# A change to a kernel

A Trainium2 kernel in raw Bass. Each change is traced through the code before it is run; then its result is given, and at the end why.

## The inputs

From the reference program:

~~~python
D_MODEL = 1024
BATCH = 1
SEQ = 512
DEPTH = 1
CHUNK = 64
Q_BLOCK = 128
CONV_DIM = D_MODEL // 2
CONV_WIDTH = 3
N_HEADS = 8
NOPE_DIM = 64
ROPE_DIM = 32
V_DIM = 64
Q_LORA = 384
KV_LORA = 256
ROPE_THETA = 10000.0
D_FF = 2816
PLE_DIM = 256
EPS = 1e-6
QK_DIM = NOPE_DIM + ROPE_DIM
SPLIT_SIZES = (CONV_DIM, CONV_DIM, CONV_DIM, Q_LORA, KV_LORA, ROPE_DIM, D_MODEL, D_MODEL)
N_IN = CONV_DIM * 3 + Q_LORA + KV_LORA + ROPE_DIM + 2 * D_MODEL
DEPTH_2 = 2
N_MIXERS = 3
EXPAND = 2
D_INNER = EXPAND * D_MODEL
GLA_HEADS = 4
GLA_DK = D_MODEL // GLA_HEADS
GLA_DV = D_INNER // GLA_HEADS
GLA_RANK = 16
GLA_GATE_NORM = 16.0
GLA_CHUNK = 64
DSA_HEADS = 16
DSA_HEAD_DIM = D_INNER // DSA_HEADS
IDX_HEADS = 8
IDX_DIM = 64
TOPK_MAX = 256
ATTN_SCALE = DSA_HEAD_DIM ** -0.5
INDEX_SCALE = (IDX_HEADS ** -0.5) * (IDX_DIM ** -0.5)
CONV_WIDTH_2 = 31
ROPE_THETA_2 = 500000.0
DSA_ROT_DIM = DSA_HEAD_DIM // 4
IDX_ROT_DIM = IDX_DIM // 4
ALPHA = (2 * DEPTH_2) ** 0.25
NORM_EPS = 1e-5
def setup_inputs(seed=0):
    out = dict(first_inputs(seed))
    for name, value in second_inputs(seed + 1).items():
        if name != "x":
            out[name + "_2"] = value
    return out
def setup_inputs(seed=0):
    import zlib
    import numpy as np
    out = dict(_drawn_inputs(seed))
    spreads = {}
    factors = {'g_q_lat': 8.0,
     'g_kv_lat': 7.359,
     'b_ffn_conv': 7.149,
     'gla_b_a_2': 7.194,
     'gla_gn_g_2': 8.0}
    for name, (base, spread) in spreads.items():
        noise = np.random.default_rng([zlib.crc32(name.encode()), seed]).standard_normal(out[name].shape)
        drawn = base * np.exp(spread * noise) if base else spread * noise
        out[name] = __import__('jax').numpy.asarray(drawn.astype(out[name].dtype))
    for name, factor in factors.items():
        out[name] = (out[name] * factor).astype(out[name].dtype)
    return out
~~~

## The kernel

This version passes the check below. Parts that the changes do not touch are left out, as marked.

~~~python
import numpy as np
from contextlib import ExitStack
import concourse.bass as bass
from concourse import mybir
F32 = mybir.dt.float32
F32R = mybir.dt.float32r
I32 = mybir.dt.int32
U32 = mybir.dt.uint32
ACT = mybir.ActivationFunctionType
ALU = mybir.AluOpType
P = 128
T = 512
QT = T // P
D = 1024
KD = D // P
# ... lines 16 to 20 left out
JF = DFF // P
# ... lines 22 to 27 left out
GH, GDK, GDV, GRANK = 4, 256, 512, 16
# ... lines 29 to 45 left out
U0 = {}
_n = 0
for _name, _count in STAGES:
    U0[_name] = _n
# ... lines 50 to 52 left out
RAW = 4
SLOTS = 2
# ... lines 55 to 125 left out
    def __init__(self, sem, names, n=1):
        self.sem, self.names, self.n = sem, names, n
# ... lines 128 to 131 left out
    def at(self, name, i=0):
        return i * self.per + (self.credit + self.names.index(name) + 1)
    def done(self, ins, name):
        assert self.names[self.next] == name, (self.names[self.next], name)
        self.next = (self.next + 1) % self.per
        ins.then_inc(self.sem, 1)
# ... lines 138 to 143 left out
def build(nc, ins, out):
    ctx = ExitStack()
    with ctx:
# ... lines 147 to 151 left out
        w_hi = sb("w_hi", [P, SLOTS, 8, P], F32R)
        w_lo = sb("w_lo", [P, SLOTS, 8, P], F32R)
        op_hi = sb("op_hi", [P, KD, T], F32R)
        op_lo = sb("op_lo", [P, KD, T], F32R)
# ... lines 156 to 158 left out
        ebuf = eb[:, 0:8, :]
# ... lines 160 to 167 left out
        ps = [ctx.enter_context(nc.psum_tensor(f"bank{b}", [P, T], F32)) for b in range(8)]
        def const(name):
            width = dict(CONST_COLS)[name]
            return cst[:, C0[name]:C0[name] + width]
# ... lines 172 to 175 left out
        def pair(at, n, x=r2):
# ... lines 177 to 195 left out
        ga_hi, ga_lo = pair(22, 5)
# ... lines 197 to 234 left out
        split_ready = sem("split_ready")
        unit_done = sem("unit_done")
# ... lines 237 to 243 left out
        S = {}
        def stage(name, n, act, dve, pe):
            S[name] = {"act": Steps(sem(f"act_{name}"), act, n), "dve": Steps(sem(f"dve_{name}"), dve, n),
                       "pe": Steps(sem(f"pe_{name}"), pe, n)}
        M8 = range(KD)
        stage("start", 1,
              [f"{a}{m}" for m in M8 for a in ("hi", "sq")] + ["sqrt", "sin", "abs"],
              [f"{a}{m}" for m in M8 for a in ("lo", "acc") if (a, m) != ("acc", 0)]
# ... lines 252 to 254 left out
        stage("lat", 1,
# ... lines 256 to 260 left out
        stage("attn", 1,
# ... lines 262 to 265 left out
        stage("mix", KD // 2,
              sum([[f"sa{x}", f"sb{x}", f"hi{x}"] for x in "ab"], []),
              sum([[f"{a}{x}" for a in ("ga", "gb", "ma", "mb", "mx", "lo")] for x in "ab"], []), [])
        stage("wo", 1, ["ph0", "ph1"] + [f"{a}{m}" for m in range(KD - 1) for a in ("f", "sq")] + [f"sq{KD - 1}", f"f{KD - 1}"],
              ["pl0", "pl1"] + [f"v{m}" for m in range(1, KD - 1)], [])
        stage("res1", 1, ["e0", "sqrt", "e1", "hi0", "e2", "e3", "hi1"]
# ... lines 272 to 274 left out
              ["e0", "sum", "e1", "root", "e2"] + [f"r{m}" for m in M8] + ["row2"])
        for half in (0, 1):
            stage(f"up{half}", HJ, ["g0", "ge", "v0", "hi"],
                  ["g", "g1", "g2", "v", "v1", "v2", "pr", "lo"], [])
            if half == 0:
                stage("rope", 1, ["sin", "abs", "cos", "ph0", "ph1"],
                      ["pos", "ang0", "ang1", "turn", "whole", "red1", "red2", "red3", "clip", "quarter", "sin0", "sin1", "pl0", "pl1"], [])
                stage("down0", 2, [f"f{m}" for m in range(4)], [], [])
            else:
                stage("down1", 1, [f"sq{m}" for m in M8],
                      ["f0", "f1", "v1"] + [f"{a}{m}" for m in range(2, KD - 2) for a in "fv"] + [f"f{KD - 2}", f"v{KD - 2}", f"f{KD - 1}"], [])
        def res_pairs(first, later):
            return [x for m in range(0, KD, 2) for x in [f"{a}{m + n}" for n in range(2) for a in first] + [f"{later}{m}", f"{later}{m + 1}"]]
        stage("res2", 1, ["e4", "sqrt", "e5", "hi0", "e6", "e7", "hi1", "k0", "k1"] + res_pairs(["hi"], "k")[4:],
              ["rs"] + res_pairs(["sc", "h"], "lo"), ["e4", "sum", "e5", "root", "e6"])
        stage("ple1", 1, ["g0", "g1", "sq0", "g2", "sq1", "g3", "sq2", "sq3"] + [f"{a}{m}" for m in range(4, KD) for a in ("g", "sq")],
# ... lines 291 to 298 stand in the diff
            return gla_names(p, f"x{b}kt", f"h{b}kt", *[f"x{b}s{j}" for j in range(QT)])
        def gla_queries_act(b, p):
            return gla_names(p, f"h{b}ks", *[f"x{b}j{j}" for j in range(QT)])
        def gla_scan_dve(b, p):
            return gla_names(p, f"s64{b}", f"sgl{b}", f"ne{b}", f"po{b}")
        def gla_queries_dve(b, p):
            return gla_names(p, *[f"m{b}j{j}" for j in range(QT)])
        def gla_gated(p):
            return gla_names(p, *[f"z{b}" for b in GLA_BLOCKS])
        VH, VL = [f"vh{t}" for t in range(QT)], [f"vl{t}" for t in range(QT)]
# ... lines 309 to 316 stand in the diff
            first, inner, last, n = p == 0, 0 < p < GH - 1, p == GH - 1, p + 1
            gla_act += gla_names(p, "ath") + gla_names(n, *["k1c"] * first)
            gla_act += gla_names(n, *["q0c"] * inner, "h0qt") + gla_names(n, "x0kt", *["k0c"] * inner) + gla_keys_act(0, n)[1:]
            gla_act += gla_names(n, *["q1c"] * inner) + gla_queries_act(0, n) + gla_names(n, *["k1c"] * (not first), "h0qj")
            gla_act += gla_names(p, *["z3", "z0"] * last, *[f"osq{b}" for b in GLA_BLOCKS])
            gla_act += gla_names(n, *["x1qt", "x1kt"] * inner) + gla_names(p, *["z3", "z0"] * inner, "osqrt", "oh0", "oh3")
            gla_act += gla_names(p, *["z1", "z2"] * (not first), "oh1", "oh2")
            gla_act += gla_names(n, *(VH + ["x1qt", "h1qt", "x1kt"]) * first, *["h1qt"] * (not first)) + gla_keys_act(1, n)[1:] + gla_queries_act(1, n)
            gla_act += gla_names(n, *VH * (not first), "h1qj") + gla_names(n + 1, "x0qt")
            gla_dve += gla_names(p, *[f"ad{j}" for j in range(QT)], *[f"{a}{j}" for j in range(QT) for a in ("ac", "ao")][:-1], "atl")
            gla_dve += gla_names(n, "m0qt", "l0qt", "m0kt", "l0kt", "m0ks", "l0ks") + gla_queries_dve(0, n) + gla_names(n, "l0qj")
            gla_dve += gla_names(p, *[f"oacc{b}" for b in GLA_BLOCKS]) + gla_scan_dve(1, n) * (not first) + gla_names(n, *["m1qt"] * (not first))
            gla_dve += gla_names(p, "on3", "on0", *["on1", "on2"] * first, "ors", "oz0", "oz3", "ol0", "ol3", *["on1"] * (not first), "oz1",
                                 *["on2"] * (not first), "oz2", "ol1", "ol2")
            if first:
                gla_dve += gla_names(n, *VL) + gla_scan_dve(1, n) + gla_names(n, "m1qt", "l1qt", "m1kt") + gla_names(p, "y0")
                gla_dve += gla_names(n, "l1kt", "m1ks") + gla_names(p, "y1") + gla_names(n, "l1ks") + gla_names(p, "y2") + gla_queries_dve(1, n)
                gla_dve += gla_names(p, "y3") + gla_names(n, "l1qj") + gla_names(p, "y4", "y5") + gla_scan_dve(0, n + 1) + gla_names(p, "y6", "y7")
            elif inner:
                gla_dve += gla_names(n, "l1qt", "m1kt", "l1kt", "m1ks", "l1ks") + gla_queries_dve(1, n) + gla_names(n, "vl0", "vl1", "vl2")
                gla_dve += gla_names(p, "y0") + gla_names(n, "l1qj") + gla_names(p, "y1") + gla_names(n, "vl3") + gla_names(p, "y2")
                gla_dve += gla_scan_dve(0, n + 1) + gla_names(p, "y3", *["y4", "y5", "y6", "y7"] * (n < GH - 1))
            else:
                gla_dve += gla_names(p - 1, "y4", "y5", "y6", "y7")
            OUT, Y = [f"o{b}" for b in GLA_BLOCKS], [f"y{m}" for m in M8 if m % 2 == 0]
            gla_pe += gla_names(p, *OUT, "osum")
            if first:
                gla_pe += gla_names(n, "A0") + gla_names(p, *Y) + gla_names(n, "A1")
            elif inner:
                gla_pe += gla_names(n, "A0") + gla_names(p, *Y[:4 if n < GH - 1 else 2]) + gla_names(n, "A1")
            else:
                gla_pe += gla_names(p - 1, *Y[2:])
        stage("gla", 1, gla_act, gla_dve, gla_pe)
        def ln_stage(name):
            stage(name, 1, ["ph0", "ph1", "s2n"] + [f"sq{m}" for m in M8] + [f"e{m}" for m in range(4)] + ["sqrt", "e4", "e5", "hi0", "e6", "hi1", "e7", "h0", "h1"]
# ... lines 352 to 354 left out
                  + [x for m in M8 for x in [f"lo{m}"] + ([f"a{m + 2}", f"b{m + 2}"] if m < KD - 2 else [])],
                  ["y0", "y2", "row", "part", "y4", "y6", "e0", "e1", "total", "e2", "squares", "e4", "e5", "mean", "root", "e6"])
        def ple_stage(name, t):
            first = ["g0", "g1", "hi0", "g2", "hi1", "t0", "g3", "hi2", "t1", "hi3", "t2", "t3"]
            late = [x for m in range(4, KD) for x in (f"g{m}", f"hi{m}", f"t{m}")]
            if t:
                stage(name, 1, first + late,
                      [x for m in range(4) for x in [f"e{m}"] + ([f"lo{m - 1}"] if m else []) + [f"h{m}"]] + ["lo3"]
                      + [x for m in range(4, KD) for x in (f"e{m}", f"h{m}", f"lo{m}")], [])
            else:
                stage(name, 1, [f"g{m}" for m in M8], [f"{a}{m}" for m in M8 for a in ("e", "h")], [])
        ln_stage("ln1")
# ... lines 367 to 379 left out
        stage("idx", 1, idx_act, idx_dve + ["ca2", "ca3"]
# ... lines 381 to 427 left out
        def _(sp):
            def load(u, r):
                sp.dma_start(raw[:, r, :], ins["weights"][bass.ds(u, 1)].rearrange("a p n -> (a p) n")).then_inc(landed[r], 16)
            def load_attn(name, r):
                if name[0] != "V":
                    n = int(name[1:])
                    load_from(U0["attn"] + n + (NH if name[0] == "c" else 0), r)
# ... lines 435 to 439 left out
            def load_dsa(u, name, r):
                n = int(name[1:].partition("c")[0])
                u0 = U0["dsa"] - 2
                if name[0] == "z":
                    load_from(u0 + n, r)
                elif name[0] == "p":
                    load_from(u0 + n + (DH if n < DH // 2 + 2 else DH + KD), r)
# ... lines 447 to 452 left out
            def load_from(u, r):
                sp.dma_start(raw[:, r, :], ins["weights"][u]).then_inc(landed[r], 16)
            n = LOADS
            load_from(0, 0)
# ... lines 457 to 459 left out
            load_from(1, 1)
# ... lines 461 to 463 left out
            for u in range(2, RAW):
                load_from(u, u)
            for i, name in enumerate(("positions", "positions_2")):
                sp.dma_start(rope_cos[:, i].bitcast(I32), ins[name].broadcast_to([P, T])).then_inc(pos_in, 16)
            def load_gla(name, r):
# ... lines 469 to 472 left out
                load_from(U0["gla"] - 2 + 16 * p + at, r)
# ... lines 474 to 476 left out
            gla_first, gla_rounds = U0["gla"] // RAW, U0["ln1"] // RAW
            for u in range(RAW, first * RAW):
                sp.wait_ge(split_ready, u - RAW + 1)
                if u < U0["attn"]:
                    load_from(u, u % RAW)
                elif u < U0["mix"]:
                    load_attn(ATTN_UNITS[u - U0["attn"]], u % RAW)
                elif u < U0["mix"] + 6:
                    load_from(U0["mix"] - 2 + first_columns[u - U0["mix"]], u % RAW)
                else:
                    load_from(u - 2, u % RAW)
            def load_rounds(first, rounds, ahead=2):
                with sp.Fori(first, rounds) as k:
                    for r in range(RAW):
                        sp.wait_ge(split_ready, k * RAW + (r - RAW + 1))
                        load(k * RAW + (r - ahead), r)
# ... lines 493 to 504 stand in the diff
            load_rounds(gla_rounds, rounds)
            for u in range(rounds * RAW, n):
                sp.wait_ge(split_ready, u - RAW + 1)
                if U0["dsa"] <= u < U0["ln2"]:
                    load_dsa(u, DSA_UNITS[u - U0["dsa"]], u % RAW)
                else:
                    load_from(u - 2, u % RAW)
            end = S[ORDER[-1]]
            for m in M8:
# ... lines 514 to 519 left out
        def _(pool):
# ... lines 521 to 524 left out
            def split(u, r, free, w=8 * P):
                s = r % SLOTS
                if free:
                    pool.wait_ge(unit_done, u - (SLOTS - 1))
                hi = w_hi[:, s].rearrange("p k n -> p (k n)")[:, 0:w]
                lo = w_lo[:, s].rearrange("p k n -> p (k n)")[:, 0:w]
# ... lines 531 to 533 left out
                pool.tensor_tensor(lo, raw[:, r, 0:w], hi.bitcast(F32), ALU.subtract).then_inc(split_ready, 1)
            first, rounds = -(-U0["mix"] // RAW), LOADS // RAW
            for u in range(first * RAW):
# ... lines 537 to 540 left out
                else:
                    pool.wait_ge(landed[r], 16 * (u // RAW + 1 - missing(u)))
                    split(u, r, u >= SLOTS, 5 * P if u in heads else 8 * P)
# ... lines 544 to 551 left out
        def _(pe):
            def split_mm(o, ah, al, bh, bl, start, stop, skip=False):
                pe.matmul(o, ah, bh, start=start, stop=False, skip_group_check=skip)
                pe.matmul(o, ah, bl, start=False, stop=False, skip_group_check=skip)
                return pe.matmul(o, al, bh, start=False, stop=stop, skip_group_check=skip)
            def blocks(o, s, kbs, xh, xl, stop=True, start=True):
                for n, (kb, k) in enumerate(kbs):
                    mm = split_mm(o, w_hi[:, s, kb], w_lo[:, s, kb], xh[:, k], xl[:, k],
                                  start and n == 0, stop and n == len(kbs) - 1)
                return mm
            def unit(u, parity, bank, xh=op_hi, xl=op_lo):
                pe.wait_ge(split_ready, u + 1)
                blocks(ps[bank][:, :], parity, [(k, k) for k in range(8)], xh, xl).then_inc(unit_done, 1)
# ... lines 565 to 576 left out
            def blockwise(u0, before, units=range(4)):
                d = S[before]["dve"]
                for c in units:
                    pe.wait_ge(split_ready, u0 + c + 1)
# ... lines 581 to 595 left out
            pe.wait_ge(split_ready, u + 5)
# ... lines 597 to 599 left out
            blocks(ps[5][:, :], 0, [(k, k) for k in range(6, KD)], op_hi, op_lo, start=False).then_inc(unit_done, 1)
            pe.wait_ge(d.sem, d.at("rs_q"))
            z.done(row(ps[7], ln_column(3)), "root_q")
            pe.wait_ge(split_ready, u + 6)
# ... lines 604 to 609 left out
            blocks(ps[6][:, :], 1, [(k, k) for k in range(6, KD)], op_hi, op_lo, start=False).then_inc(unit_done, 1)
            lat_d = d
            a, d, z = enter(pe, "pe", "attn", ())
            def conv_unit(n, first, end):
# ... lines 614 to 617 left out
                if first == 0:
                    pe.wait_ge(split_ready, u + 1)
# ... lines 620 to 625 left out
            def mix_gate(n, first, end):
                u = U0["mix"] + n
                if first == 0:
                    pe.wait_ge(split_ready, u + 1)
# ... lines 630 to 636 left out
            def mla_query(n):
# ... lines 638 to 640 left out
                pe.wait_ge(split_ready, u + 1)
# ... lines 642 to 644 left out
            def mla_key(n):
# ... lines 646 to 648 left out
                blocks(ps[0][:, :], attn_unit(f"h{n}") % 2, [(3 + k, k) for k in range(2)], kvn_hi, kvn_lo).then_inc(unit_done, 1)
# ... lines 650 to 686 left out
            for k in range(2):
                u = attn_unit(f"V{k}")
                pe.wait_ge(split_ready, u + 1)
# ... lines 690 to 736 left out
            def mix_out(u, s, m):
                pe.wait_ge(split_ready, u + 1)
                blocks(ps[4 * m + 2][:, :], s, [(k, k) for k in range(4)], ya_hi, ya_lo)
                blocks(ps[4 * m + 3][:, :], s, [(4 + k, k) for k in range(4)], ob_hi, ob_lo).then_inc(unit_done, 1)
# ... lines 741 to 762 left out
            for m in range(KD):
                u = U0["wo"] + m
                pe.wait_ge(split_ready, u + 1)
# ... lines 766 to 769 left out
                else:
                    blocks(ps[0][:, :], u % 2, [(k, k) for k in range(KD - 1)], mix_hi, mix_lo, stop=False)
                    pe.wait_ge(mix_d.sem, mix_d.at("lob", mix_last))
                    blocks(ps[0][:, :], u % 2, [(KD - 1, KD - 1)], mix_hi, mix_lo, start=False).then_inc(unit_done, 1)
# ... lines 774 to 781 left out
            a, d, z = enter(pe, "pe", "res1", (), drained=False)
            pe.wait_ge(split_ready, U0["res1"] + 1)
# ... lines 784 to 802 left out
            for c in range(4):
                s = (u + c) % 2
                pe.wait_ge(split_ready, u + c + 1)
# ... lines 806 to 822 left out
            pe.wait_ge(split_ready, u + 1)
            pe.wait_ge(a.sem, a.at(f"sq{KD - 2}"))
            blocks(ps[4][:, :], u % 2, [(k, k) for k in range(3)], op_hi, op_lo, stop=False)
            pe.wait_ge(d.sem, d.at("rs2"))
            z.done(row(ps[6], ln_column(3)), "row2")
            blocks(ps[4][:, :], u % 2, [(k, k) for k in range(3, KD)], op_hi, op_lo, start=False).then_inc(unit_done, 1)
            res1_a = a
            for half in (0, 1):
# ... lines 831 to 833 left out
                if half:
                    for n in range(2):
                        unit(u + n, (u + n) % 2, 4 + n)
                    with pe.Fori(0, (HJ - 1) // 2) as i:
                        for e in range(2):
                            blk = i * 2 + (1 + e)
                            for n, x in enumerate("gv"):
                                pe.wait_ge(d.sem, d.at("pr" if x == "g" else "lo", blk - 2))
                                unit(blk * 2 + (u + n), (u + n) % 2, (4 if e else 6) + n)
                else:
                    pe.wait_ge(res1_a.sem, res1_a.at("sqrt2"))
                    unit(u + 5, (u + 5) % 2, 5)
                    pe.wait_ge(res1_a.sem, res1_a.at("row2"))
                    for n in range(2):
                        unit(u + 6 + n, (u + n) % 2, 6 + n)
                    for blk in range(4, HJ):
                        for n, x in enumerate("gv"):
                            pe.wait_ge(d.sem, d.at("pr" if x == "g" else "lo", blk - 4))
                            unit(u + 2 * blk + n, (u + n) % 2, blk % 4 * 2 + n)
# ... lines 853 to 856 left out
                pe.wait_ge(up_d.sem, up_d.at("lo", HJ - 2))
                a, d, z = enter(pe, "pe", name, ())
                if half == 0:
                    with pe.Fori(0, 2) as i:
                        for m2 in range(2):
# ... lines 862 to 864 left out
                            for v in range(3):
                                c = 3 * m2 + v
                                pe.wait_ge(split_ready, i * 6 + (U0[name] + c + 1))
                                for kb in range(8):
# ... lines 869 to 873 left out
                                        pe.wait_ge(up_d.sem, up_d.at("lo", HJ - 1))
                                    s = (U0[name] + c) % 2
                                    mm = split_mm(ps[2 * m2 + m][:, :], w_hi[:, s, kb], w_lo[:, s, kb],
# ... lines 877 to 880 left out
                else:
                    for g in range(KD // 2):
# ... lines 883 to 885 left out
                        for v in range(3):
                            u = U0[name] + 3 * g + v
                            pe.wait_ge(split_ready, u + 1)
                            for kb in range(min(8, 2 * HJ - 8 * v)):
                                m, k = divmod(8 * v + kb, HJ)
                                if g == 0 and m == 0 and k == HJ - 1:
                                    pe.wait_ge(up_d.sem, up_d.at("lo", HJ - 1))
# ... lines 893 to 900 stand in the diff
                        k = 2 * c + kk
                        pe.wait_ge(a.sem, a.at(f"hi{k}"))
                        for m in range(4):
                            if k == 0 and m >= 2 and embedded:
                                pe.wait_ge(a.sem, a.at(f"e{4 + m}"))
                            pe.matmul(ps[m][:, :], w_hi[:, s, 4 * kk + m], op_hi[:, k], start=k == 0, stop=False)
                            pe.matmul(ps[m][:, :], w_lo[:, s, 4 * kk + m], op_hi[:, k], start=False, stop=False)
                        pe.wait_ge(d.sem, d.at(f"lo{k}"))
                        for m in range(4):
                            mm = pe.matmul(ps[m][:, :], w_hi[:, s, 4 * kk + m], op_lo[:, k], start=False, stop=k == KD - 1)
                    mm.then_inc(unit_done, 1)
            down_a, down_d = a, d
            a, d, z = enter(pe, "pe", "res2", (), drained=False)
            pe.wait_ge(split_ready, U0["res2"] + 1)
# ... lines 915 to 917 left out
            ple_part("res2", 4, 2, p_hi, p_lo)
# ... lines 919 to 921 left out
            ple_part("res2", 5, 3, p_hi, p_lo)
            pe.wait_ge(d.sem, d.at("rs"))
            z.done(row(ps[6], ln_column(4)), "root")
            for m in (2, 3):
                pe.wait_ge(a.sem, a.at(f"e{m + 2}"))
                ple_part("res2", m + 4, m, p_hi, p_lo)
            enter(pe, "pe", "ple1", ())
            res_blockwise(U0["ple1"], a, d, True)
            for m in range(4, KD):
                if m in (4, 7):
                    pe.wait_ge(a.sem, a.at("k6" if m == 4 else "k7"))
                unit(U0["ple1"] + m, m % 2, m)
# ... lines 934 to 940 left out
                    mm = pe.matmul(ps[4][:, t:t + 1], x[:, t * P:(t + 1) * P], ones[:, 0:1], start=n == 0 and t == 0, stop=n == 1,
                                   skip_group_check=True)
            z.done(mm, "sum")
            pe.wait_ge(d.sem, d.at("rs"))
            z.done(row(ps[5], ln_column(4)), "root")
# ... lines 946 to 959 stand in the diff
                    mm.then_inc(unit_done, 1)
            qt_h, kt_h, ks_h = ga_hi[:, 0], ga_hi[:, 1], ga_hi[:, 2]
            qt_l, kt_l, ks_l = ga_lo[:, 0], ga_lo[:, 1], ga_lo[:, 2]
            qj_h, qj_l = ga_hi[:, 3:5].rearrange("p k t -> p (k t)"), ga_lo[:, 3:5].rearrange("p k t -> p (k t)")
            ath, atl = at_hi.rearrange("p k t -> p (k t)"), at_lo.rearrange("p k t -> p (k t)")
            gla_d = d
            a, d, z = enter(pe, "pe", "gla", ())
            def gla_gate(b, p):
                if p == 0:
                    pe.wait_ge(gla_d.sem, gla_d.at(f"mn{4 + (3, 0, 1, 2).index(b)}"))
# ... lines 970 to 979 left out
                unit(u, u % 2, bank)
            def gla_values(c, p):
                u = gla_unit(f"v{c}_{p}")
                pe.wait_ge(split_ready, u + 1)
                for t in range(QT):
# ... lines 985 to 989 left out
                    for kk in range(2):
                        k = 2 * c + kk
                        wh = w_hi[:, u % 2, 4 * kk:4 * kk + 4].rearrange("p k n -> p (k n)")
                        wl = w_lo[:, u % 2, 4 * kk:4 * kk + 4].rearrange("p k n -> p (k n)")
                        mm = split_mm(ps[t][:, :], op_hi[:, k, t * P:(t + 1) * P], op_lo[:, k, t * P:(t + 1) * P],
                                      wh, wl, k == 0, k == KD - 1)
                mm.then_inc(unit_done, 1)
            def gla_query_key(x, p):
# ... lines 998 to 1003 left out
                unit(u, u % 2, b)
# ... lines 1005 to 1035 left out
            def gla_project(p, first=0, end=KD):
                oh, ol = gla_gated_out(p)
                name = "" if p == GH - 1 else f"_{p}"
                stage = S["ln1" if p == GH - 1 else "gla"]
                yd, yz = stage["dve"], stage["pe"]
                for m in range(first, end):
# ... lines 1042 to 1044 left out
                    if m % 2 == 0:
                        pe.wait_ge(split_ready, u + 1)
# ... lines 1047 to 1073 left out
            def ln_rows(name):
                a, d, z = S[name]["act"], S[name]["dve"], S[name]["pe"]
                def project(m):
                    c = m // 4
                    if m % 4 == 0:
                        pe.wait_ge(split_ready, U0[name] + c + 1)
# ... lines 1080 to 1108 left out
            def ln_blockwise(u0, name):
                a, d = S[name]["act"], S[name]["dve"]
                for c in range(4):
                    s = (u0 + c) % 2
                    pe.wait_ge(split_ready, u0 + c + 1)
# ... lines 1114 to 1170 left out
            enter(pe, "pe", "ln1", (), drained=False)
# ... lines 1172 to 1184 left out
            def index_part(n, first, end):
                if first == 0:
                    pe.wait_ge(split_ready, u + n + 1)
# ... lines 1188 to 1200 left out
            pe.wait_ge(split_ready, u + 7)
            blocks(ps[2][:, :], (u + 6) % 2, [(k, k) for k in range(KD)], x2_hi, x2_lo).then_inc(unit_done, 1)
            c = u + 7
            pe.wait_ge(split_ready, c + 1)
# ... lines 1205 to 1207 left out
            def index_gate(n, first, end):
                if first == 0:
                    pe.wait_ge(split_ready, dsa_unit(f"z{n}") + 1)
# ... lines 1211 to 1240 left out
            def dsa_projection(n, first, end):
                if first == 0:
                    pe.wait_ge(split_ready, dsa_unit(f"p{n}") + 1)
# ... lines 1244 to 1285 left out
            def dsa_out(pair, c, first=0, end=8):
                u = dsa_unit(f"P{pair}c{c}")
                if first == 0:
                    pe.wait_ge(split_ready, u + 1)
# ... lines 1290 to 1360 left out
        def _(act):
            def hi(steps, name, o, i_):
                steps.done(act.activation(o, i_, ACT.Copy), name)
# ... lines 1364 to 1571 left out
            for half in (0, 1):
                name = f"up{half}"
                a, d, z = enter(act, "act", name)
                def ffn_block(i, banks):
                    for n, x in enumerate("gv"):
# ... lines 1577 to 1580 left out
                        a.done(act.activation(fx[:, 5 + n, :], ps[banks + n][:, :], ACT.Identity, bias=gcol("b_ffn_conv", blk),
                                              scale=gcol("conv_ffn_w", blk + 4 * JF)), f"{x}0")
                        if n == 0:
                            act.wait_ge(d.sem, d.at("g2", i))
# ... lines 1585 to 1615 left out
                else:
                    load_roots()
                    for m in M8:
# ... lines 1619 to 1622 left out
            def res_root(bank):
                act.wait_ge(z.sem, z.at("sum"))
                a.done(act.activation(ln_column(4), ps[bank][:, 0:QT], ACT.Sqrt, bias=const("eps"), scale=1.0 / D), "sqrt")
            def res_high(m, tile):
                act.wait_ge(d.sem, d.at(f"h{m}"))
                hi(a, f"hi{m}", op_hi[:, m], tile(m))
# ... lines 1629 to 1631 left out
            a, d, z = enter(act, "act", "res2", ())
            proj_out("res2", 4, 2)
            res_root(5)
            proj_out("res2", 5, 3)
            res_high(0, res_tile)
            proj_out("res2", 6, 2)
            proj_out("res2", 7, 3)
# ... lines 1639 to 1650 left out
            def ple1_square(m):
# ... lines 1652 to 1654 left out
                a.done(act.activation(sqs(m), ebuf[:, m], ACT.Square), f"sq{m}")
# ... lines 1656 to 1667 left out
            def res3_scaled(m):
                act.wait_ge(d.sem, d.at(f"lo{m}"))
                a.done(act.activation(fbuf[:, m], last_tile(m), ACT.Copy, scale=ALPHA), f"t{m}")
            a, d, z = enter(act, "act", "res3", ())
            res_root(4)
            for m in range(0, KD, 2):
                res_high(m, last_tile)
                res_high(m + 1, last_tile)
                res3_scaled(m)
# ... lines 1677 to 1699 stand in the diff
            gsq = sweep((2, 0))
            inv = 1.0 / GATE_NORM
            a, d, z = enter(act, "act", "gla", ())
            def gla_copy_out(n, p):
                if p >= GH:
                    return
                c = QK.index(n)
                act.wait_ge(unit_done, gla_unit(f"{n}_{p}") + 1)
                act.wait_ge(d.sem, d.at(f"m{n[1]}{'j3' if n[0] == 'q' else 'ks'}_{p - 1}"))
                a.done(act.activation(h[:, c], ps[(3, 1, 0, 2)[c]][:, :], ACT.Copy, scale=GDK ** -0.5 if c < 2 else 1.0), f"{n}c_{p}")
# ... lines 1710 to 1717 left out
            def gla_query_decay(b, p):
# ... lines 1719 to 1721 left out
                a.done(act.activation(ex[:, 0:T], g64, ACT.Exp, scale=inv), f"x{b}qt_{p}")
            def gla_query_high(b, p):
# ... lines 1724 to 1730 left out
                hi(a, f"h{b}qt_{p}", ga_hi[:, 0], tm[:, 0:T])
            def gla_key_decay(b, p):
# ... lines 1733 to 1735 left out
                a.done(act.activation(ex[:, 0:T], g64, ACT.Exp, scale=-inv), f"x{b}kt_{p}")
            def gla_key_high(b, p):
# ... lines 1738 to 1740 left out
                hi(a, f"h{b}kt_{p}", ga_hi[:, 1], tm[:, 0:T])
                for j in range(QT):
                    t = slice(j * P, (j + 1) * P)
                    a.done(act.activation(ex[:, t], gl[:, t], ACT.Exp, scale=-inv, bias=st[:, 8 * b + 4 + j:8 * b + 5 + j]), f"x{b}s{j}_{p}")
            def gla_state_high(b, p):
# ... lines 1746 to 1748 left out
                hi(a, f"h{b}ks_{p}", ga_hi[:, 2], tm[:, 0:T])
                for j in range(QT):
                    q0, n = q_span(j)
                    a.done(act.activation(ex[:, q0:q0 + n], gl[:, T - n:T], ACT.Exp, scale=inv, bias=st[:, 8 * b + j:8 * b + j + 1]), f"x{b}j{j}_{p}")
            def gla_across_high(b, p):
# ... lines 1754 to 1756 left out
                hi(a, f"h{b}qj_{p}", ga_hi[:, 3:5].rearrange("p k t -> p (k t)"), tm)
# ... lines 1758 to 2031 left out
        def _(dve):
            def lo(steps, name, o, src, high):
                steps.done(dve.tensor_tensor(o, src, high.bitcast(F32), ALU.subtract), name)
# ... lines 2035 to 2040 left out
            def sync(steps, name, i=0):
                dve.wait_ge(steps.sem, steps.at(name, i))
            def at(tile, i):
                return tile[:, bass.ds(i, 1), :].rearrange("p a t -> p (a t)")
# ... lines 2045 to 2388 left out
            def res_low(m, tile):
                sync(a, f"hi{m}")
                lo(d, f"lo{m}", op_lo[:, m], tile(m), op_hi[:, m])
            a, d, z = enter(dve, "dve", "res2", ())
# ... lines 2393 to 2401 left out
            def ple1_gated(m):
                sync(a, f"g{m}")
                mul(d, f"e{m}", ebuf[:, m], ps[m][:, :], ebuf[:, m])
# ... lines 2405 to 2424 left out
            for m in range(0, KD, 2):
                res_sum(m, ebuf, "g_ple_post", ps[5][:, :], last_tile, "t")
                res_sum(m + 1, ebuf, "g_ple_post", ps[5][:, :], last_tile, "t")
                res_low(m, last_tile)
                res_low(m + 1, last_tile)
            a, d, z = enter(dve, "dve", "gla_a")
# ... lines 2431 to 2438 stand in the diff
            gate_a, gate_d = a, d
            g64, gl = fx[:, 3, :], fx[:, 4, :]
            ex, tm = fx[:, 5:7, :].rearrange("p k t -> p (k t)"), fx[:, 7:9, :].rearrange("p k t -> p (k t)")
            atf = fx[:, 9:12, :].rearrange("p k t -> p (k t)")
            gsq = sweep((2, 0))
            a, d, z = enter(dve, "dve", "gla", ())
            def gla_log_gate(m):
                sync(gate_a, f"ln{m}")
                sync(gate_d, f"mn{m}")
                d.done(dve.tensor_tensor(ebuf[:, m], gate_low(m), ebuf[:, m], ALU.subtract), f"g{m}_0")
            def gla_scans(b, p):
                if p >= GH:
                    return
                g = ebuf[:, 2 * p + b]
# ... lines 2453 to 2457 left out
                d.done(dve.tensor_tensor_scan(g64, const("reset"), g, 0.0, ALU.mult, ALU.add), f"s64{b}_{p}")
                d.done(dve.tensor_tensor_scan(gl, const("ones"), g, 0.0, ALU.mult, ALU.add), f"sgl{b}_{p}")
# ... lines 2460 to 2463 left out
            def gla_decayed(b, n, p):
# ... lines 2465 to 2476 left out
                mul(d, f"m{b}{name}_{p}", tm[:, 0:T], h[:, b if n == 0 else 2 + b], ex[:, 0:T])
            def gla_decayed_low(b, n, p):
# ... lines 2479 to 2482 left out
                lo(d, f"l{b}{name}_{p}", ga_lo[:, n], tm[:, 0:T], ga_hi[:, n])
            def gla_across(b, p):
# ... lines 2485 to 2487 left out
                for j in range(QT):
                    q0, n = q_span(j)
                    sync(a, f"x{b}j{j}_{p}")
                    mul(d, f"m{b}j{j}_{p}", tm[:, q0:q0 + n], h[:, b, T - n:T], ex[:, q0:q0 + n])
            def gla_across_low(b, p):
# ... lines 2493 to 2495 left out
                lo(d, f"l{b}qj_{p}", ga_lo[:, 3:5].rearrange("p k t -> p (k t)"), tm, ga_hi[:, 3:5].rearrange("p k t -> p (k t)"))
# ... lines 2497 to 2499 left out
            def gla_weights(p):
                sync(z, f"A1_{p}")
                dve.sem_inc(dve_held, 1)
                for j in range(QT):
# ... lines 2504 to 2506 left out
                    d.done(dve.copy_predicated(atf[:, o:o + P], const("tri").bitcast(U32), ps[4][:, j * P:(j + 1) * P]), f"ad{j}_{p}")
# ... lines 2508 to 2540 left out
                if m % 2 == 0:
                    sync(z, f"y{m}_{p}")
                else:
                    dve.wait_ge(unit_done, gla_unit(f"y{m // 2}_{p}") + 1)
                add(d, f"y{m}_{p}", fbuf[:, m], fbuf[:, m], ps[(7, 0, 1, 2)[m % 4]][:, :])
# ... lines 2546 to 2564 stand in the diff
            for t in range(QT):
                gla_value_low(t, 0)
            gla_decayed_low(1, 0, 0)
            gla_decayed(1, 1, 0)
            gla_decayed_low(1, 1, 0)
            gla_decayed(1, 2, 0)
# ... lines 2571 to 2840 left out
            def dsa_mask(q, n):
                sync(z, f"s{q}_{n}")
                bias = fx[:, 3 + q, 0:P * (q + 1)] if q else const("causal")[:, T - P:T]
# ... lines 2844 to 2907 left out
        at = 0
# ... lines 2909 to 2917 left out
        for at, c, n in pieces:
# ... lines 2919 to 3046 left out
def arrays_of(a):
    def columns(x):
# ... lines 3049 to 3065 left out
~~~

## The check

Each version is built for the chip and then run in the instruction-level simulator with its race detector on. The run must end, and the outputs must be finite and agree with the reference within bounds. A version can fail by a data race, a semaphore race, a deadlock, NaN or inf, wrong values, a read of memory that it has not written, or a refusal by the build. The simulator fills memory that was never written with NaN and refuses most reads of bytes that still belong to an earlier tile.

## Change 1, to the kernel above

~~~diff
--- before.py
+++ after.py
@@ -291,8 +291,10 @@
               ["e0", "e1", "e2", "v1", "e3", "v2", "v3"] + [f"{a}{m}" for m in range(4, KD - 1) for a in "ev"] + [f"e{KD - 1}"], [])
         stage("res3", 1, ["sqrt"] + res_pairs(["hi"], "t"), ["rs"] + res_pairs(["sc", "h"], "lo"), ["sum", "root"])
         QK = ["q0", "q1", "k0", "k1"]
-        stage("gla_a", 1, QK + ["ah"] + [f"{a}{m}" for a in ("ab", "ex", "ln") for m in M8],
-              ["zero_at", "al"] + [f"mn{m}" for m in M8], [f"a{m}" for m in range(KD - 1)])
+        rank_rows = 96
+        gla_low_unit, gla_up_unit = U0["gla_a"] + 3, U0["gla_a"] + 5
+        stage("gla_a", 1, ["ah0", "ah1"] + QK + [f"ab{m}" for m in M8] + ["ex0", "ex1", "ln0", "ln1"] + [f"{a}{m}" for a in ("ex", "ln") for m in range(2, KD)],
+              ["zero_at", "al", "w_lo", "w_hi"] + [f"mn{m}" for m in M8], [f"a{m}" for m in range(KD - 1)])
         def gla_names(p, *names):
             return [f"{x}_{p}" for x in names if 0 <= p < GH]
         def gla_keys_act(b, p):
@@ -309,8 +311,8 @@
         gla_act = (gla_names(0, "x0qt", "h0qt") + gla_keys_act(0, 0) + gla_queries_act(0, 0) + gla_gated(0)
                    + gla_names(0, "h0qj", "x1qt", "x1kt", *VH, "h1qt") + gla_keys_act(1, 0)[1:] + gla_names(1, "q0c")
                    + gla_queries_act(1, 0) + gla_names(1, "k0c") + gla_names(0, "h1qj") + gla_names(1, "q1c", "x0qt"))
-        gla_dve = (gla_names(0, "g0", "g1") + gla_scan_dve(0, 0) + gla_names(0, "g2", "m0qt", "g3", "l0qt", "m0kt", "g4", "l0kt", "g5", "m0ks", "g6", "l0ks")
-                   + gla_queries_dve(0, 0) + gla_names(0, "g7", "l0qj") + gla_scan_dve(1, 0) + gla_names(0, "m1qt", *VL, "l1qt", "m1kt", "l1kt", "m1ks", "l1ks")
+        gla_dve = (gla_names(0, "g0", "g1") + gla_scan_dve(0, 0) + gla_names(0, *[f"g{m}" for m in range(2, KD)], "m0qt", "l0qt", "m0kt", "l0kt", "m0ks", "l0ks")
+                   + gla_queries_dve(0, 0) + gla_names(0, "l0qj") + gla_scan_dve(1, 0) + gla_names(0, "m1qt", *VL, "l1qt", "m1kt", "l1kt", "m1ks", "l1ks")
                    + gla_queries_dve(1, 0) + gla_names(0, "l1qj") + gla_scan_dve(0, 1))
         gla_pe = gla_names(0, "A0", "A1")
         for p in range(GH):
@@ -493,12 +495,15 @@
             def load_round(k):
                 for u in range(k * RAW, (k + 1) * RAW):
                     sp.wait_ge(split_ready, u - RAW + 1)
-                    load_from(U0["res1"] - 1 if u == U0["res2"] else u - 1 if U0["up0"] <= u < U0["res2"] else u - 2, u % RAW)
+                    load_from(U0["res1"] - 1 if u == U0["res2"] else u - 1 if u in (*range(U0["up0"], U0["res2"]), gla_low_unit) else u - 3 if u == gla_low_unit + 1 else u - 2, u % RAW)
             load_rounds(first, U0["up0"] // RAW)
             load_round(U0["up0"] // RAW)
             load_rounds(U0["up0"] // RAW + 1, U0["res2"] // RAW, 1)
             load_round(U0["res2"] // RAW)
-            load_rounds(U0["res2"] // RAW + 1, gla_first)
+            low_round = gla_low_unit // RAW
+            load_rounds(U0["res2"] // RAW + 1, low_round)
+            for k in range(low_round, gla_first):
+                load_round(k)
             for u in range(gla_first * RAW, gla_rounds * RAW):
                 sp.wait_ge(split_ready, u - RAW + 1)
                 load_gla(GLA_UNITS[u - U0["gla"]], u % RAW)
@@ -893,8 +898,8 @@
                                 mm = split_mm(ps[(2 * g + m) % 4][:, :], w_hi[:, u % 2, kb], w_lo[:, u % 2, kb],
                                               f_hi[:, k], f_lo[:, k], k == 0, k == HJ - 1)
                             mm.then_inc(unit_done, 1)
-            def res_blockwise(u, a, d, embedded):
-                for c in range(4):
+            def res_blockwise(u, a, d, embedded, columns=range(4)):
+                for c in columns:
                     s = (u + c) % 2
                     pe.wait_ge(split_ready, u + c + 1)
                     for kk in range(2):
@@ -946,14 +951,17 @@
             res3_a, res3_d = a, d
             a, d, z = enter(pe, "pe", "gla_a", ())
             u = U0["gla_a"]
-            res_blockwise(u, res3_a, res3_d, False)
-            unit(u + 4, 0, 4)
-            pe.wait_ge(d.sem, d.at("al"))
-            pe.wait_ge(split_ready, u + 6)
+            res_blockwise(u, res3_a, res3_d, False, range(3))
+            pe.wait_ge(split_ready, u + 4)
+            blocks(ps[4][:, :], (u + 3) % 2, [(k, k) for k in range(KD - 2)], op_hi, op_lo, stop=False)
+            pe.wait_ge(res3_d.sem, res3_d.at(f"lo{KD - 1}"))
+            blocks(ps[4][:, :], (u + 3) % 2, [(k, k) for k in range(KD - 2, KD)], op_hi, op_lo, start=False).then_inc(unit_done, 1)
+            res_blockwise(u + 1, res3_a, res3_d, False, range(3, 4))
+            pe.wait_ge(d.sem, d.at("w_hi"))
             for m in range(KD):
                 if m >= 4:
                     pe.wait_ge(d.sem, d.at(f"mn{m - 4}"))
-                mm = blocks(ps[4 + (m + 1) % 4][:, :], 1, [(m, 0)], ga_hi, ga_lo)
+                mm = pe.matmul(ps[4 + (m + 1) % 4][:, :], w_hi[0:rank_rows, (u + 5) % 2, m], ga_hi[0:rank_rows, 0], start=True, stop=True)
                 if m < KD - 1:
                     z.done(mm, f"a{m}")
                 else:
@@ -1677,23 +1685,25 @@
                 res3_scaled(m + 1)
             a, d, z = enter(act, "act", "gla_a")
             load_p(ins["p_2"][0:2])
-            act.wait_ge(unit_done, U0["gla_a"] + 4)
+            act.wait_ge(unit_done, gla_low_unit + 1)
+            for n in range(2):
+                hi(a, f"ah{n}", ga_hi[32 * n:32 * n + 32, 0], ps[4][0:32, :])
+            act.wait_ge(unit_done, U0["gla_a"] + 5)
             for c, n in enumerate(QK):
                 a.done(act.activation(h[:, c], ps[c][:, :], ACT.Copy, scale=GDK ** -0.5 if c < 2 else 1.0), n)
-            act.wait_ge(unit_done, U0["gla_a"] + 5)
-            hi(a, "ah", ga_hi[:, 0], ps[4][:, :])
             for m in M8:
                 if m < KD - 1:
                     act.wait_ge(z.sem, z.at(f"a{m}"))
                 else:
                     act.wait_ge(unit_done, U0["gla_a"] + 6)
                 a.done(act.activation(ebuf[:, m], ps[4 + (m + 1) % 4][:, :], ACT.Abs, bias=gcol("gla_b_a_2", m)), f"ab{m}")
-            for m in M8:
-                act.wait_ge(a.sem, a.at(f"ab{m}"))
-                a.done(act.activation(ebuf[:, m], ebuf[:, m], ACT.Exp, scale=-1.0), f"ex{m}")
-            for m in M8:
-                act.wait_ge(a.sem, a.at(f"ex{m}"))
-                a.done(act.activation(ebuf[:, m], ebuf[:, m], ACT.Ln, bias=const("one")), f"ln{m}")
+            for some in (range(2), range(2, KD)):
+                for m in some:
+                    act.wait_ge(a.sem, a.at(f"ab{m}"))
+                    a.done(act.activation(ebuf[:, m], ebuf[:, m], ACT.Exp, scale=-1.0), f"ex{m}")
+                for m in some:
+                    act.wait_ge(a.sem, a.at(f"ex{m}"))
+                    a.done(act.activation(ebuf[:, m], ebuf[:, m], ACT.Ln, bias=const("one")), f"ln{m}")
             g64, gl = fx[:, 3, :], fx[:, 4, :]
             ex, tm = fx[:, 5:7, :].rearrange("p k t -> p (k t)"), fx[:, 7:9, :].rearrange("p k t -> p (k t)")
             atf = fx[:, 9:12, :].rearrange("p k t -> p (k t)")
@@ -2431,8 +2441,12 @@
             def gate_low(m):
                 return h[:, 2 + m] if 2 <= m < 6 else fx[:, 5 + m if m < 2 else m - 6, :]
             d.done(dve.memset(fx[:, 9:12, :], 0.0), "zero_at")
-            sync(a, "ah")
-            lo(d, "al", ga_lo[:, 0], ps[4][:, :], ga_hi[:, 0])
+            sync(a, "ah1")
+            lo(d, "al", ga_hi[64:96, 0], ps[4][0:32, :], ga_hi[0:32, 0])
+            dve.wait_ge(split_ready, gla_up_unit + 1)
+            s = gla_up_unit % SLOTS
+            d.done(dve.tensor_copy(w_hi[32:64, s], w_lo[0:32, s]), "w_lo")
+            d.done(dve.tensor_copy(w_hi[64:96, s], w_hi[0:32, s]), "w_hi")
             for m in M8:
                 sync(a, f"ab{m}")
                 d.done(dve.tensor_scalar(gate_low(m), ps[4 + (m + 1) % 4][:, :], gcol("gla_b_a_2", m), 0.0, ALU.add, ALU.min), f"mn{m}")
@@ -2546,19 +2560,15 @@
             gla_log_gate(0)
             gla_log_gate(1)
             gla_scans(0, 0)
-            gla_log_gate(2)
+            for m in range(2, KD):
+                gla_log_gate(m)
             gla_decayed(0, 0, 0)
-            gla_log_gate(3)
             gla_decayed_low(0, 0, 0)
             gla_decayed(0, 1, 0)
-            gla_log_gate(4)
             gla_decayed_low(0, 1, 0)
-            gla_log_gate(5)
             gla_decayed(0, 2, 0)
-            gla_log_gate(6)
             gla_decayed_low(0, 2, 0)
             gla_across(0, 0)
-            gla_log_gate(7)
             gla_across_low(0, 0)
             gla_scans(1, 0)
             gla_decayed(1, 0, 0)
~~~

### Trace

1. The diff, hunk by hunk.
 - Stage lists: `gla_a` ACT becomes `ah0, ah1`, QK, `ab*`, `ex0 ex1 ln0 ln1`, then ex2..7 and ln2..7. DVE gains `w_lo`, `w_hi`. `rank_rows`, `gla_low_unit` (U0+3) and `gla_up_unit` (U0+5) are new.
 - `gla_dve`: g3..g7 move forward, directly behind g2 and the scan names.
 - SP: `load_round` remaps two units, and the rounds from `low_round` to `gla_first` become static.
 - PE: `res_blockwise` takes `columns`. The low-rank unit (bank 4) runs before column 3. The up projection is one 96-row matmul per m, banks 4..7.
 - ACT: bank 4 rows 0:32 are copied twice into `ga_hi`, before QK; exp/ln order is split.
 - DVE: the residue goes to `ga_hi[64:96, 0]`, and two copies build `w_hi[32:64]` and `w_hi[64:96]`.
 - DVE gla: log gates 3..7 move forward.

2. Name order. With u = U0["gla_a"], the ACT code emits ah0, ah1, q0, q1, k0, k1, ab0..7. Its loop `for some in (range(2), range(2, KD))` then gives ex0 ex1 ln0 ln1 and ex2..ex7 ln2..ln7. The list gives the same order. DVE emits zero_at=1, al=2, w_lo=3, w_hi=4, mn0=5..mn7=12, as listed. In gla, DVE emits g0 g1, scans, g2..g7, m0qt, l0qt, m0kt, l0kt, m0ks, l0ks, m0j0..3, l0qj, scans; the new list matches. The assert in `done` holds on the printed lines. A use of the old name `ah` in left-out lines cannot be excluded, but every printed use is converted.

3. Do the remapped loads bring the right weights? Ordinarily unit v loads v-2. The low-rank unit was u+4 with index u+2; now it is u+3 with `u - 1`, that is U0+2. Column 3 was unit u+3 with index U0+1; now unit U0+4 with `u - 3` gives U0+1. Unit u+5 keeps U0+3. Both agree.
 For rounds: the later loop starts at `gla_first * RAW` and indexes `GLA_UNITS[u - U0["gla"]]`, so U0["gla"] must be a multiple of 4. PE's u+5 is its last gla_a unit, so U0["gla"] = u+6 and u is 2 mod 4. `low_round` covers u+2..u+5 and `gla_first` is the next round, so exactly one static round is added. Its units u+2 and u+5 take `u - 2`, as before. Each raw slot still waits `split_ready >= u - RAW + 1` and increments `landed[r]` once per round through `load_from`. Counts are unchanged.

4. PE columns. `range(3)` covers units u, u+1, u+2 and k=0..5, banks 0..3 left open (`stop=k == KD-1`). Unit u+3 waits split_ready u+4, slot (u+3)%2 = 1, bank 4, k=0..5. Those hi and lo parts were already awaited for columns 0..2. It then waits `lo7` of res3; `res_low` syncs hi7 first, and lo6 is earlier on the in-order DVE. k=6,7 then end with stop=True and unit_done becomes u+4. `res_blockwise(u + 1, ..., range(3, 4))` has c=3: slot (u+4)%2 = 0, split_ready u+5, k=6,7, start=False. Unit_done becomes u+5. Does the bank 4 group disturb banks 0..3? The Trainium skill's "PSUM — Partial Sum Buffer" limits the first-matmul clear to the one bank written, so the open sums survive.

5. Was bank 4 still being read when unit u+3 starts? Its last contents were res3's `sum`, read by ACT `sqrt`. PE already waited for `rs` before `root`, and lo7 is later still. Whether `rs` syncs `sqrt` is in left-out lines, but lo7 depends on the scaled residual built from that root. Bank 4 is free.

6. `ga_hi` writes now begin at unit_done u+4, instead of u+5. What can still run on PE? Only column 3, which reads `op_hi`, `op_lo` and weight slot 0, writing banks 0..3. `op_hi` is its own `sb` tensor, while `ga_hi` is `pair(22, 5)` in r2. All res3 DVE work is behind lo7, and the ACT copies `t*` precede on its own queue. The earlier start meets no printed conflicting reader. QK now waits for u+5, which is when all eight k have been summed.

7. Operand chain. ACT writes rows 0:32 (ah0) and 32:64 (ah1) from `ps[4][0:32]`. DVE `sync(a, "ah1")` covers both by count. `al` reads `ps[4][0:32]` and `ga_hi[0:32]`, writes rows 64:96. Only one input is PSUM and both inputs start in quadrant 0. ACT and DVE reads of bank 4 are ordered by that sync. While `al` runs, ACT's QK reads banks 0..3, so there is no shared bank.

8. Weight chain. DVE waits `split_ready >= gla_up_unit + 1` = u+6, so Pool has finished unit u+5 in slot 1 before the copies. `w_hi[32:64]` takes `w_lo[0:32]`, and `w_hi[64:96]` takes `w_hi[0:32]`. Sources and destinations are disjoint, so there is no read-after-write between neighbouring copies. Shapes are [32, 8, 128] on both sides, all F32R. Could Pool overwrite slot 1? Unit u+7 waits `unit_done >= u+6`, which follows the last up matmul, itself behind `w_hi`. Could this deadlock? Split of u+5 needs unit_done u+4, given by unit u+3 without any DVE gla_a step. It closes.

9. PE dropped `split_ready >= u + 6`; it waits `d.at("w_hi")`, and DVE carries the Pool wait. ACT's `ah1` is carried through `al`. Matmul m contracts rows 0:96: hi·w_hi + hi·w_lo + lo·w_hi, the three products of `split_mm`. Rows 0..31 contain all 16 ranks if padding is at the end. GRANK is 16; the host packing is left out. Rows 96:128 of both operands are not read. A start at partition 0 with 96 rows fits the 32-row strips, and `start=True, stop=True` is a complete group per bank.

10. Bank reuse. m=0,1,2 use banks 5,6,7; m=3 uses bank 4, after `al` has read it. m=4 uses bank 5 after mn0, and mn0 syncs ab0, so ACT and DVE have both read. m=7 uses bank 4 after mn3. The last matmul raises unit_done to u+6, awaited by ab7. Bank 5 previously held res3's root, read by DVE before lo7.

11. Later overwrite of `ga_hi[:, 0]` by h0qt: ACT passed unit_done u+6, so all reads and DVE's row writes are finished. `ga_lo[:, 0]` is no longer written in gla_a; its next printed writer is l0qt, before use in gla.

12. Moved gates. g0, g1 read `fx[:, 5]` and `fx[:, 6]` before the scans; x0qt and the x0j steps, writing in `fx[:, 5:7]`, come only after, as before. g2..g5 read `h[:, 4..7]`, g6 and g7 read `fx[:, 0]` and `fx[:, 1]`, none later than before, so no overwriter gets ahead. Each syncs `ln{m}` and `mn{m}`. Does ln7 wait on the gla DVE? ACT reaches ln7 before its gla stage, depending only on ab and ex. No cycle arises. Splitting ex/ln keeps each wait on an earlier ACT step.

13. Weighing. No ordering, shape or count fault is found. The riskiest new access is DVE's in-place write to weight slot 1; it closes with `dve.wait_ge(split_ready, gla_up_unit + 1)` before and `pe.wait_ge(d.sem, d.at("w_hi"))` after. Residual risk lies in host padding of the rank and in left-out names. The forecast is a pass.

Verdict before the run: it passes the check (chance of passing: 88 in 100).

### Result

The version passed the check. It also gave the right result on a Trainium2 chip.

## Why change 1 passed

A near version failed with a data race:

~~~text
PsumBankConflict: PSUM bank conflict (core 0): PE WRITE(bank6) and the earlier DVE READ(bank6) both use PSUM bank 6, partitions 0-31, and nothing orders them: the earlier instruction is DVE instruction #612 and engine PE is only synchronized with DVE instructions through #607.
Prior Instruction I-12992 : DVE TensorTensor wait:S[act_res3]>=31 out=[dt.float32r@op_lo_set+3072:[[4096, 128], [1, 512]]] in=[dt.float32@bank6_set:[[512, 128], [1, 512]], dt.float32@op_hi_set+3072:[[4096, 128], [1, 512]]] op=AluOpType.subtract  update:S[dve_res3]++1
[cut]
~~~

From that version to this one:

~~~diff
--- before.py
+++ after.py
@@ -954,7 +954,7 @@
             res_blockwise(u, res3_a, res3_d, False, range(3))
             pe.wait_ge(split_ready, u + 4)
-            blocks(ps[6][:, :], (u + 3) % 2, [(k, k) for k in range(KD - 2)], op_hi, op_lo, stop=False)
+            blocks(ps[4][:, :], (u + 3) % 2, [(k, k) for k in range(KD - 2)], op_hi, op_lo, stop=False)
             pe.wait_ge(res3_d.sem, res3_d.at(f"lo{KD - 1}"))
-            blocks(ps[6][:, :], (u + 3) % 2, [(k, k) for k in range(KD - 2, KD)], op_hi, op_lo, start=False).then_inc(unit_done, 1)
+            blocks(ps[4][:, :], (u + 3) % 2, [(k, k) for k in range(KD - 2, KD)], op_hi, op_lo, start=False).then_inc(unit_done, 1)
             res_blockwise(u + 1, res3_a, res3_d, False, range(3, 4))
             pe.wait_ge(d.sem, d.at("w_hi"))
@@ -1688,5 +1688,5 @@
             act.wait_ge(unit_done, gla_low_unit + 1)
             for n in range(2):
-                hi(a, f"ah{n}", ga_hi[32 * n:32 * n + 32, 0], ps[6][0:32, :])
+                hi(a, f"ah{n}", ga_hi[32 * n:32 * n + 32, 0], ps[4][0:32, :])
             act.wait_ge(unit_done, U0["gla_a"] + 5)
             for c, n in enumerate(QK):
@@ -2443,5 +2443,5 @@
             d.done(dve.memset(fx[:, 9:12, :], 0.0), "zero_at")
             sync(a, "ah1")
-            lo(d, "al", ga_hi[64:96, 0], ps[6][0:32, :], ga_hi[0:32, 0])
+            lo(d, "al", ga_hi[64:96, 0], ps[4][0:32, :], ga_hi[0:32, 0])
             dve.wait_ge(split_ready, gla_up_unit + 1)
             s = gla_up_unit % SLOTS
~~~

The easiest place to break is the new early write of the low-rank product. `blocks(ps[4][:, :], ..., range(KD - 2) ..., stop=False)` is issued before `pe.wait_ge(res3_d.sem, res3_d.at(f"lo{KD - 1}"))`. At that point `res_blockwise(..., range(3))` has brought PE only through `lo5` of res3, so its target bank must already have no reader left.

Bank 4 meets that. It last held res3's `sum`, which ACT reads in `res_root(4)`. PE waits for `rs` before `root`, and `lo5` comes later on DVE. The line by which `rs` waits for `sqrt` is left out.

The near version used `ps[6]`. The message shows DVE subtracting from bank 6 into op_lo+3072, with nothing ordering PE's write after it. Since 6 x 512 = 3072, that is `lo6`, so `last_tile(6)` lies in bank 6. The list order lo5, sc6, h6, sc7, h7, lo6 puts the reader five instructions after the sync point, with four between them, which matches #607 and #612. The PE wait that covers `lo6` stands after the first `blocks` call, too late for it.

The deciding rule comes from the message and the skill's PSUM page: two engines on one bank and quadrant need an order. Later writes to bank 6, at m=1, follow both `lo7` and `w_hi`.

The trace in hindsight. The forecast was right. Steps 4, 7 and 8 carried it: k=0..5 already awaited, the residue after `ah1`, and the weight copies fenced by `split_ready` and `w_hi`.

Step 5 is false in its use of "lo7 is later still": the first bank 4 write precedes PE's `lo7` wait, and PE is then synchronized only through `lo5`. What frees bank 4 is the wait for `rs`, with `lo5` after it. The step never asked which banks the res3 tiles occupy, the point on which the near version fails.

Step 5's link from `rs` to `sqrt` and step 9's rank padding rested on left-out lines. The pass, on simulator and chip, shows right results with that padding and settles the doubt about left-out uses of `ah`.

To carry over. When a matmul group is started earlier, before a wait that used to precede it, take the last step the PE has really awaited at its first write and check that every earlier read or write of the chosen PSUM bank, on each other engine, lies at or before that step.
